# A change to a kernel

A Trainium2 kernel in raw Bass. Each change is traced through the code before it is run; then its result is given, and at the end why.

## The inputs

From the reference program:

~~~python
D_MODEL = 1024
BATCH = 1
SEQ = 2048
DEPTH = 1
ATT_HEADS = 8
ATT_KV_HEADS = 2
HEAD_DIM = 64
ATT_WIDTH = ATT_HEADS * HEAD_DIM
KV_WIDTH = ATT_KV_HEADS * HEAD_DIM
IDX_HEADS = 8
IDX_DIM = 64
TOPK_MAX = 256
Q_BLOCK = 128
ROPE_THETA = 500000.0
ROPE_FRACTION = 4
HG_HEADS = 4
HG_KDIM = 128
HG_VDIM = 128
HG_FWIDTH = HG_HEADS * HG_KDIM
HG_WIDTH = HG_HEADS * HG_VDIM
CHUNK = 64
MIX_WIDTH = ATT_WIDTH + HG_WIDTH
D_FF = ((-(-8 * D_MODEL // 3) + 255) // 256) * 256
NORM_EPS = 1e-6
IN_SPLITS = (ATT_WIDTH, KV_WIDTH, KV_WIDTH, IDX_HEADS * IDX_DIM, IDX_DIM, IDX_HEADS,
             HG_FWIDTH, HG_FWIDTH, HG_WIDTH, HG_WIDTH)
IN_WIDTH = sum(IN_SPLITS)
kernel_name = "hymba_dsa_hgrn2_sandwich_layer"
_drawn_inputs = setup_inputs
def setup_inputs(seed: int = 0) -> dict:
    key = jax.random.key(seed)
    ks = jax.random.split(key, 13)
    f32 = jnp.float32
    def w(k, shape, fan_in):
        return jax.random.normal(k, shape, f32) * (fan_in ** -0.5)
    def gain(k, shape):
        return 1.0 + 0.02 * jax.random.normal(k, shape, f32)
    return {
        "x": jax.random.normal(ks[0], (BATCH, SEQ, D_MODEL), f32),
        "norm_pre_mix": gain(ks[1], (DEPTH, D_MODEL)),
        "w_in": w(ks[2], (DEPTH, D_MODEL, IN_WIDTH), D_MODEL),
        "w_out": w(ks[3], (DEPTH, MIX_WIDTH, D_MODEL), MIX_WIDTH),
        "norm_post_mix": gain(ks[4], (DEPTH, D_MODEL)),
        "hg_lower_bound": jax.random.normal(ks[5], (DEPTH + 1, HG_FWIDTH), f32),
        "hg_out_norm": gain(ks[6], (DEPTH, HG_WIDTH)),
        "norm_pre_ffn": gain(ks[7], (DEPTH, D_MODEL)),
        "w_gate": w(ks[8], (DEPTH, D_MODEL, D_FF), D_MODEL),
        "w_up": w(ks[9], (DEPTH, D_MODEL, D_FF), D_MODEL),
        "w_down": w(ks[10], (DEPTH, D_FF, D_MODEL), D_FF),
        "norm_post_ffn": gain(ks[11], (DEPTH, D_MODEL)),
    }
def setup_inputs(seed=0):
    import zlib
    import numpy as np
    out = dict(_drawn_inputs(seed))
    spreads = {}
    factors = {'norm_post_mix': 3.496,
     'hg_out_norm': 3.459,
     'norm_pre_ffn': 3.443,
     'norm_post_ffn': 4.894}
    for name, (base, spread) in spreads.items():
        noise = np.random.default_rng([zlib.crc32(name.encode()), seed]).standard_normal(out[name].shape)
        drawn = base * np.exp(spread * noise) if base else spread * noise
        out[name] = __import__('jax').numpy.asarray(drawn.astype(out[name].dtype))
    for name, factor in factors.items():
        out[name] = (out[name] * factor).astype(out[name].dtype)
    return out
~~~

## The kernel

This version passes the check below. Parts that the changes do not touch are left out, as marked.

~~~python
from contextlib import ExitStack
import numpy as np
import concourse.bass as bass
from concourse import mybir
F32 = mybir.dt.float32
F32R = mybir.dt.float32r
BF16 = mybir.dt.bfloat16
ALU = mybir.AluOpType
ACT = mybir.ActivationFunctionType
AX_X = mybir.AxisListType.X
P = 128
T, D = 2048, 1024
NB = T // P
KD = D // P
HEADS, KV, HD = 8, 2, 64
GROUP = HEADS // KV
ATT = HEADS * HD
IH = 8
TOPK = 256
HG, HK = 4, 128
# ... lines 21 to 23 left out
ROPE = 8
THETA = 500000.0
SPLITS = (512, 128, 128, 512, 64, 8, 512, 512, 512, 512)
Q0, K0, V0, QI0, KI0, WI0, HQ0, HF0, HI0, HG0 = [sum(SPLITS[:n]) for n in range(10)]
IN_W = sum(SPLITS)
CHUNKS = [(HQ0 + 342 * n, 342) for n in range(5)] + [(HQ0 + 1710, 338)] + [(338 * n, 338) for n in range(4)]
# ... lines 30 to 33 left out
IDX_SCALE = (IH ** -0.5) * (HD ** -0.5)
# ... lines 35 to 40 left out
SB = 512
NS = T // SB
TS = SB // P
def shape_constants():
    t = np.arange(P)
    ident = np.eye(P, dtype=np.float32)
# ... lines 47 to 59 left out
    rope = np.stack([np.cos(ang), np.sin(ang)], 1).astype(np.float32)
    rope = np.ascontiguousarray(rope.reshape(NB, P, 2, half).transpose(1, 0, 2, 3))
    return dict(c_ident=ident, c_sums=sums, c_pick=pick, c_causal=causal, c_rope=rope)
class Carried:
    def __init__(self, nc, ctx):
        def sb(name, shape):
            return ctx.enter_context(nc.sbuf_tensor(name, shape, F32))
# ... lines 67 to 91 stand in the diff
              (3, AT_COLS), (1, AT_COLS)]
    chunks = [(s, col) for s, cols in PASSES for col in cols]
# ... lines 94 to 114 left out
    with ExitStack() as ctx:
        def sb(name, shape, dt=F32):
            return ctx.enter_context(nc.sbuf_tensor(name, shape, dt))
        def psum(name, shape):
            return ctx.enter_context(nc.psum_tensor(name, shape, F32))
        def sem(name):
            return ctx.enter_context(nc.semaphore("p_" + name))
# ... lines 122 to 129 left out
        ident = kept.ident
        ss = sb("ss_p", [P, 4])
        var = sb("var_p", [P, 4])
        rstd = sb("rstd_p", [P, 4])
        mhalf = sb("mhalf_p", [P, HG])
# ... lines 135 to 139 left out
        row = sb("row_h", [P, 2, IN_W - HQ0])
# ... lines 141 to 172 left out
        row_in = [sem("row_in0"), sem("row_in1")]
# ... lines 174 to 177 left out
        stored = [sem("stored0"), sem("stored1")]
        pool_step, dve_step = sem("pool_step"), sem("dve_step")
        bounds_step, sums_ready = sem("bounds_step"), sem("sums_ready")
        sa_full, sa_free_act, sa_free_dve = sem("sa_full"), sem("sa_free_act"), sem("sa_free_dve")
# ... lines 182 to 207 left out
        def pair(key):
            return SA[:, use[key] % 2, :]
# ... lines 210 to 215 left out
        def wait_pair_full(eng, key):
            eng.wait_ge(sa_full, use[key] + 1)
        def linker(eng, step):
            count = [0]
            def link(ins):
                count[0] += 1
                ins.then_inc(step, 1)
                eng.wait_ge(step, count[0])
            return link
        def heads(ap, n=HG):
            return ap.rearrange("p (h t) -> p h t", h=n)
# ... lines 227 to 245 left out
            def store(n):
                sp.wait_ge(staged, n + 2)
                c0, w = CHUNKS[chunks[chunk_of(n)][1]]
                t = 4 * chunks[chunk_of(n)][0] + n % 4
                rows = proj_d[t * P:(t + 2) * P, c0:c0 + w].rearrange("(i p) e -> p i e", p=P)
                sp.dma_start(rows, stage[:, n // 2 % 2, :, 0:w]).then_inc(stored[n // 2 % 2], 16)
# ... lines 252 to 441 left out
        def _(dve):
# ... lines 443 to 565 left out
            for b in range(NB):
# ... lines 567 to 591 left out
                new_state(b)
# ... lines 593 to 599 stand in the diff
        def _(pe):
            t = nc.tensor
            def turn(i):
# ... lines 603 to 716 left out
HID = 5
# ... lines 718 to 724 stand in the diff
    FIRST_TWO = min(b for b in range(NB) if pairs_of(b) == 2)
# ... lines 726 to 740 left out
    for s in range(NS):
# ... lines 742 to 750 left out
        first = [("up", s, 0, m, half, part) for part in range(2) for m in range(2) for half in range(2)]
# ... lines 752 to 863 left out
    for s in range(-1, NS - 1):
# ... lines 865 to 867 left out
        last = at["out", s + 1, 0, 0, 0] - 1
# ... lines 869 to 875 left out
        for k in window:
            so_far += weight[k]
            first = done
# ... lines 879 to 883 left out
    with ExitStack() as ctx:
        def sb(name, shape, dt=F32):
            return ctx.enter_context(nc.sbuf_tensor(name, shape, dt))
        def sb_two(name, shape, raw_name, raw_shape):
            at = -(-nc.sbuf_base // 32) * 32
            rounded = sb(name, shape, F32R)
            return rounded, nc.alloc_sbuf_tensor_at(raw_name, raw_shape, F32, offset=at)
        def psum(name, shape):
            return ctx.enter_context(nc.psum_tensor(name, shape, F32))
# ... lines 893 to 901 stand in the diff
        bias = sb("bias", [P, 2, T], BF16)
# ... lines 903 to 915 left out
        top8 = sb("top8", [P, 8])
# ... lines 917 to 927 stand in the diff
        h_lo = sb("h2_lo", [P, KD, SB], F32R)
        share_a = nc.alloc_sbuf_tensor_at("share_a", [P, 2, D], F32, offset=h_at + 4 * KD // 2 * SB)
        share_b = nc.alloc_sbuf_tensor_at("share_b", [P, 2, D], F32, offset=h_at + 4 * KD * SB + 4 * KD // 2 * SB)
        w_two, w_land = sb_two("wd", [P, RING, 2, SB], "wd_land", [P, RING, 2, SB])
        w_hi, w_lo, w_raw = w_two[:, :, 0, :], w_two[:, :, 1, :], w_land[:, :, 1, :]
        hid, tile = sb_two("hid", [P, HID, 2, SB], "tile", [P, HID, D])
# ... lines 934 to 961 stand in the diff
        w_hi_ready, w_lo_ready = sem("w_hi_ready"), sem("w_lo_ready")
# ... lines 963 to 978 left out
        use, reader, pt_order, idx_order, hi_order = {}, [], {}, {}, {}
# ... lines 980 to 1016 left out
        TAIL = (done, len(items))
        enter_items(*TAIL)
        def pair(key):
            return SA[:, use[key] % 2, :]
        def rows_of(key):
            return HD if key[0] == "keys" else P
# ... lines 1023 to 1025 left out
        for key in hi_order:
            highs_upto.append((highs_upto[-1] if highs_upto else 0) + (1 if key[0] == "keys" else 2))
        pair_read = []
        counts = {"act": 0, "dve": 0}
        for key in use:
# ... lines 1031 to 1037 stand in the diff
                counts[who] += 1
                pair_read.append((sa_free_act if who == "act" else sa_free_dve, counts[who]))
        def wait_pair_read(eng, n):
            eng.wait_ge(*pair_read[n])
        def wait_pair_free(eng, key):
            if use[key] >= 2:
                wait_pair_read(eng, use[key] - 2)
        def wait_pair_full(eng, key):
            eng.wait_ge(sa_full, use[key] + 1)
        def wait(eng, semaphore, value):
            if value > 0:
                eng.wait_ge(semaphore, value)
        def wait_piece(eng, x):
            eng.wait_ge(piece_done, done_count[x])
# ... lines 1052 to 1063 left out
        LAST_STEP = len(items) + 4
        def linker(eng, step):
            count = [0]
            def link(ins):
                count[0] += 1
                ins.then_inc(step, 1)
                eng.wait_ge(step, count[0])
            return link
        def heads(ap, n):
            return ap.rearrange("p (h t) -> p h t", h=n)
# ... lines 1074 to 1083 left out
        def wait_summed(eng, s, i):
            if added_later(s):
                eng.wait_ge(share_added, TS * (s - 1) + i + 1)
            else:
# ... lines 1088 to 1107 stand in the diff
                    wait_piece(sp, items[unit_last[u - RING]])
                if u - RING in stored_no:
                    sp.wait_ge(split_stored[u % RING], 16 * stored_no[u - RING])
                if u not in split_no:
                    first = keeper(u)
                    sp.wait_ge(split_stored[first % RING], 16 * stored_no[first])
                    at = kept_at[(kind,) + units[u][2:]]
                    sp.dma_start(w_two[:, u % RING].bitcast(F32), split_d[at]).then_inc(w_in[u % RING], 16)
                    return
                to = w_raw[:, u % RING, :]
                if kind == "up":
                    f, m, half = units[u][2:]
                    c0 = m * D + half * SB
# ... lines 1121 to 1136 left out
            def store_part(s, i):
                t = TS * s + i
                wait_piece_read(sp, ("part", s, 1, 1, i))
                sp.dma_start(x1_d[t * P:(t + 1) * P, :], acc[:, i, :]).then_inc(part_stored[i], 16)
            def load_part(s, i):
                t = TS * s + i
                if s == LAST:
                    wait_pair_full(sp, ("att", NB - 1, HEADS - 1, pairs_of(NB - 1) - 1))
# ... lines 1145 to 1148 left out
                sp.wait_ge(part_stored[i], 16 * s)
# ... lines 1150 to 1156 stand in the diff
            def load_x(s, i):
                t = TS * s + i
                sp.dma_start(tile[:, X_HOME[i], :], a["x"][0, t * P:(t + 1) * P, :]).then_inc(x_in[i], 16)
            def load_back(s, i):
                t = TS * s + i
                sp.wait_ge(x1_stored[i], 16 * (s + 1))
                sp.dma_start(tile[:, BACK_HOME[i], :], x1_d[t * P:(t + 1) * P, :]).then_inc(back_in[i], 16)
            def store_x1(s, i):
                t = TS * s + i
                sp.wait_ge(x1_ready, t + 1)
                sp.dma_start(x1_d[t * P:(t + 1) * P, :], acc_of(s)[:, i, :]).then_inc(x1_stored[i], 16)
# ... lines 1168 to 1175 left out
            def after(n):
# ... lines 1177 to 1231 left out
            for u in range(RING):
                if u == 2:
                    load_halves(EARLY[0])
                if u == 4:
# ... lines 1236 to 1266 stand in the diff
                sp.wait_ge(x1_stored[i], 16 * NS)
                sp.wait_ge(out_stored[i], 16 * NS)
        @block.gpsimd
# ... lines 1270 to 1285 stand in the diff
            def root(n):
# ... lines 1287 to 1292 left out
                g.tensor_tensor(rstd[:, c], var[:, c], mhalf[:, 0:1], ALU.pow).then_inc(rstd_ready, 1)
            def step(n):
                for what, back, ends in (("mix", 2, last_out), ("x1", 4, last_out), ("ff", 2, last_down)):
                    if ends(n - back):
                        s, i = item_at(n - back)[1], item_at(n - back)[4]
                        root(root_no(s, what, i))
            def fill(key):
                for n in range(*fills.get(key, (0, 0))):
# ... lines 1301 to 1307 stand in the diff
                fill(("s", b))
                for h in range(HEADS):
                    if h == HEADS - 2:
# ... lines 1311 to 1320 left out
        def _(act):
            s_ = nc.scalar
            def high(key):
                what, b = key
# ... lines 1325 to 1328 left out
                else:
                    to, scale = (qT, -SM_SCALE) if what == "q" else (qiT, 1.0)
                    for odd in range(2):
                        of = heads(pair(key)[odd * HD:(odd + 1) * HD, 0:4 * P], 4)
# ... lines 1333 to 1353 left out
            def softmax(b, h):
                if pairs_of(b) == 2:
                    act.wait_ge(nmx_ready, HEADS * (b - FIRST_TWO) + h + 1)
                else:
                    wait_pair_read(act, use["att", b, h, 0])
                pr = prob[:, h % 2, 0:NK(b)]
                s_.activation(pr, pr, ACT.Exp, bias=nmx[:, h:h + 1], scale=-1.0,
                              accum_out=den[:, h:h + 1]).then_inc(prob_ready, 1)
            def turned_probs(b, h, p):
                wait_pair_full(act, ("pT", b, h, p))
                for c in range(2 * p, min(2 * p + 2, NCH(b))):
                    w = min(512, NK(b) - 512 * c)
# ... lines 1366 to 1375 stand in the diff
            def square(n, i):
                wait(act, ss_ready, n - 1)
                wait(act, rstd_ready, n - 11)
                s_.activation(act_up[:, n % 2, :].bitcast(BF16), acc_of(n // 12)[:, i, :], ACT.Square, scale=D ** -0.5,
                              accum_out=ss[:, n % 12:n % 12 + 1]).then_inc(ss_ready, 1)
# ... lines 1381 to 1406 left out
            def step(n):
                x, y = item_at(n), item_at(n - 1)
                if y[0] in ("part", "out", "down") and read_by(y) == "act":
                    evict(y)
                if ends_up(y, 0):
                    tanh(y)
                if last_out(n - 2):
                    s, i = item_at(n - 2)[1], item_at(n - 2)[4]
                    wait_summed(act, s, i)
                    square(root_no(s, "mix", i), i)
                if last_out(n - 4):
                    s, i = item_at(n - 4)[1], item_at(n - 4)[4]
                    act.wait_ge(x1_ready, TS * s + i + 1)
                    square(root_no(s, "x1", i), i)
                if last_down(n - 2):
                    s, i = item_at(n - 2)[1], item_at(n - 2)[4]
                    wait_piece_read(act, item_at(n - 2))
                    square(root_no(s, "ff", i), i)
                if x[0] == "half":
                    turned_high(x, HALF_AT[x[1]], HALF_AT[x[1]] + KD // 2)
                if x[0] == "turn":
                    turned_high(x, 0, KD // 2)
                if x[0] == "gap":
                    if x[2] == 0:
                        wait_summed(act, x[1], TS - 1)
                    turned_high(x, 0, KD)
                for u in splits_at.get(n, []):
                    split_unit(u)
            def fill(key):
                for n in range(*fills.get(key, (0, 0))):
                    step(n)
            for key in openings(-1, 0):
# ... lines 1439 to 1444 stand in the diff
                        fill(("i", b, c, h))
                softmax(b, 0)
                fill(("s", b))
                for h in range(HEADS):
                    for key in openings(b, h):
# ... lines 1450 to 1457 stand in the diff
                    if pairs_of(b) == 2:
                        turned_probs(b, h, 1)
                        fill(("C", b, h))
# ... lines 1461 to 1466 stand in the diff
        def _(dve):
# ... lines 1468 to 1475 left out
            def low(key):
                what, b = key
# ... lines 1478 to 1571 left out
            def scores(b, h):
                back = HEADS * b + h - 2
                if back >= 0:
                    bb, hh = divmod(back, HEADS)
                    wait_pair_full(dve, ("pT", bb, hh, pairs_of(bb) - 1))
                dve.wait_ge(bias_ready, b + 1)
                for p in range(pairs_of(b)):
# ... lines 1579 to 1582 left out
                    least = mnp[:, h, p:p + 1] if pairs_of(b) == 2 else nmx[:, h:h + 1]
                    v.tensor_tensor_reduce(prob[:, h % 2, cols], pair(key)[:, 0:w], bias[:, b % 2, cols], 1.0,
                                           -TAKEN, ALU.add, ALU.min, least).then_inc(sa_free_dve, 1)
# ... lines 1586 to 1597 stand in the diff
            def turned_low(x, k0, k1):
                dve.wait_ge(h_hi_ready, h_order[x] + 1)
                tok = slice(x[2] * P, (x[2] + 1) * P)
                v.tensor_tensor(h_lo[:, k0:k1, tok], heads(turned_at(x), k1 - k0),
# ... lines 1602 to 1621 left out
            def add_piece(x):
                kind, s, g, half, i = x
# ... lines 1624 to 1661 left out
            def step(n):
                x, y, z = item_at(n), item_at(n - 1), item_at(n - 2)
                if y[0] in ("out", "down") and read_by(y) == "dve":
                    add_piece(y)
                if last_out(n - 1) and added_later(y[1]):
                    add_share(y[1], y[4])
                if ends_up(y, 1):
                    hidden(y)
                if ends_up(z, 0):
                    gate(z)
                if x[0] == "half":
                    turned_low(x, HALF_AT[x[1]], HALF_AT[x[1]] + KD // 2)
                if x[0] == "turn":
                    turned_low(x, 0, KD // 2)
                if last_out(n - 5):
                    norm_x1(item_at(n - 5)[1], item_at(n - 5)[4])
                if x[0] == "gap":
                    turned_low(x, 0, KD)
                if last_out(n - 3):
                    add_mix(item_at(n - 3)[1], item_at(n - 3)[4])
                for u in splits_at.get(n - 1, []):
                    split_unit(u)
                if last_down(n - 4):
                    finish(item_at(n - 4)[1], item_at(n - 4)[4])
# ... lines 1686 to 1691 left out
            for b in range(NB):
# ... lines 1693 to 1721 stand in the diff
            t = nc.tensor
            taken = []
            def take(key):
                assert use[key] == len(taken), key
                taken.append(key)
                wait_pair_free(pe, key)
# ... lines 1728 to 1739 stand in the diff
                t.matmul(to, q[:, 0], k, start=True, stop=False)
# ... lines 1741 to 1757 left out
            def turn_probs(b, h, p):
                key = ("pT", b, h, p)
                if p == 0:
                    pe.wait_ge(prob_ready, HEADS * b + h + 1)
                take(key)
                for j in range(min(8, b + 1 - 8 * p)):
                    last = t.transpose(pair(key)[:, j * P:(j + 1) * P], prob[:, h % 2, (8 * p + j) * P:(8 * p + j + 1) * P],
# ... lines 1765 to 1782 stand in the diff
                elif piece[x] >= 3:
                    wait_piece_read(pe, pieces[piece[x] - 3])
                for k in range(KD if x[0] == "gap" else KD // 2):
                    last = t.transpose(turned_at(x)[:, k * P:(k + 1) * P], rows[:, k * P:(k + 1) * P], ident[:])
                last.then_inc(sa_full if x[0] == "gap" else piece_done, 1)
            def item(n):
# ... lines 1789 to 1854 left out
            for b in range(NB):
                if 2 <= b + 1 < NB:
                    wait_pair_read(pe, use["keys", b + 1])
                    pe.wait_ge(doubled["qi"], b)
# ... lines 1859 to 1870 stand in the diff
                        open_split(key)
# ... lines 1872 to 1874 left out
                    if NCH(b) == 1:
                        turn_probs(b, h, 0)
                        if h >= 1:
# ... lines 1878 to 1890 stand in the diff
    return np.concatenate([w[:, :, c:c + n].reshape(P, KD * n) for c, n in CHUNKS], 1)
# ... lines 1892 to 1894 left out
def build(nc, a, out):
    proj_d = nc.dram_tensor("proj_d", [T, IN_W], F32, kind="Internal").ap()
    mix_d = nc.dram_tensor("mix_d", [T, D], F32, kind="Internal").ap()
    ctx = ExitStack()
    kept = Carried(nc, ctx)
# ... lines 1900 to 1906 stand in the diff
def kernel(**inputs):
# ... lines 1908 to 1924 left out
~~~

## The check

Each version is built for the chip and then run in the instruction-level simulator with its race detector on. The run must end, and the outputs must be finite and agree with the reference within bounds. A version can fail by a data race, a semaphore race, a deadlock, NaN or inf, wrong values, a read of memory that it has not written, or a refusal by the build. The simulator fills memory that was never written with NaN and refuses most reads of bytes that still belong to an earlier tile.

## Change 1, to the kernel above

~~~diff
--- before.py
+++ after.py
@@ -67,25 +67,25 @@
         self.ident = sb("ident", [P, P])
         self.causal = sb("causal", [P, P])
         self.rope = sb("rope", [P, T // P, 2, ROPE])
+        xt_at = -(-nc.sbuf_base // 32) * 32
         self.xt = sb("xt", [P, 3, D])
         flat = self.xt.rearrange("p n d -> p (n d)")
         self.row = flat[:, 0:2 * HQ0].rearrange("p (n d) -> p n d", n=2)
-        self.rt = flat[:, 2 * HQ0:2 * HQ0 + 4 * (KV + HEADS) * ROPE].rearrange("p (n h d) -> p n h d", n=4, d=ROPE)
+        self.values = [nc.alloc_sbuf_tensor_at(f"values{n + 1}", [P, 4, P], F32R, offset=xt_at + 4 * (HQ0 + 4 * P * n))
+                       for n in range(3)]
+        self.small = flat[:, HQ0 + 12 * P:3 * D]
         self.const_in = ctx.enter_context(nc.semaphore("c_const_in"))
         self.row_in = [ctx.enter_context(nc.semaphore(f"c_row_in{n}")) for n in range(2)]
-def turned_rows(g, eng, link, kept, rt, b):
-    eng.wait_ge(kept.row_in[b % 2], 16 * (b // 2 + 1))
-    r = kept.row[:, b % 2, :]
-    for c0, n_heads in ((Q0, HEADS + KV), (QI0, IH + 1)):
-        x = r[:, c0:c0 + n_heads * HD].rearrange("p (h d) -> p h d", d=HD)
-        x1, x2 = x[:, :, 0:ROPE], x[:, :, ROPE:2 * ROPE]
-        cos = kept.rope[:, b, 0:1, :].broadcast_to([P, n_heads, ROPE])
-        sin = kept.rope[:, b, 1:2, :].broadcast_to([P, n_heads, ROPE])
-        for n, (xx, cs) in enumerate(((x1, cos), (x2, sin), (x2, cos), (x1, sin))):
-            last = g.tensor_tensor(rt[:, n, 0:n_heads, :], xx, cs, ALU.mult)
-        link(last)
-        g.tensor_tensor(x1, rt[:, 0, 0:n_heads, :], rt[:, 1, 0:n_heads, :], ALU.subtract)
-        link(g.tensor_tensor(x2, rt[:, 2, 0:n_heads, :], rt[:, 3, 0:n_heads, :], ALU.add))
+def turn_heads(g, link, kept, rt, r, b, c0, n_heads):
+    x = r[:, c0:c0 + n_heads * HD].rearrange("p (h d) -> p h d", d=HD)
+    x1, x2 = x[:, :, 0:ROPE], x[:, :, ROPE:2 * ROPE]
+    cos = kept.rope[:, b, 0:1, :].broadcast_to([P, n_heads, ROPE])
+    sin = kept.rope[:, b, 1:2, :].broadcast_to([P, n_heads, ROPE])
+    for n, (xx, cs) in enumerate(((x1, cos), (x2, sin), (x2, cos), (x1, sin))):
+        last = g.tensor_tensor(rt[:, n, 0:n_heads, :], xx, cs, ALU.mult)
+    link(last)
+    g.tensor_tensor(x1, rt[:, 0, 0:n_heads, :], rt[:, 1, 0:n_heads, :], ALU.subtract)
+    return g.tensor_tensor(x2, rt[:, 2, 0:n_heads, :], rt[:, 3, 0:n_heads, :], ALU.add)
 def project_hgrn_phase(nc, a, proj_d, mix_d, kept):
     HG_COLS, AT_COLS = list(range(NH_IN)), list(range(NH_IN, NC_IN))
     PASSES = [(0, HG_COLS), (0, AT_COLS), (1, HG_COLS), (2, HG_COLS), (2, AT_COLS), (3, HG_COLS),
@@ -593,7 +593,10 @@
                 dense(slot_end(b, 7), slot_end(b, 8))
             dve.wait_ge(kept.const_in, 2 * 16)
             scratch = decay[:].rearrange("p a m t -> p (a m t)")[:, 0:4 * (KV + HEADS) * ROPE]
-            turned_rows(v, dve, link, kept, scratch.rearrange("p (n h d) -> p n h d", n=4, d=ROPE), 0)
+            scratch = scratch.rearrange("p (n h d) -> p n h d", n=4, d=ROPE)
+            dve.wait_ge(kept.row_in[0], 16)
+            for c0, n_heads in ((Q0, HEADS + KV), (QI0, IH + 1)):
+                link(turn_heads(v, link, kept, scratch, kept.row[:, 0, :], 0, c0, n_heads))
             hgrn_half(NB - 1)
             dense(begin[NB], NPROD)
         @block.tensor
@@ -718,7 +721,7 @@
 NU = 2 * 4 + 4 * NF + 2 * NF
 RING = 8
 SPLIT_KEPT = (1, 2, 3)
-def mixer_phase(nc, a, proj_d, mix_d, x1_d, split_d, out, kept):
+def mixer_phase(nc, a, proj_d, mix_d, x1_d, split_d, v_d, out, kept):
     NK = lambda b: (b + 1) * P
     NCH = lambda b: -(-NK(b) // 512)
     pairs_of = lambda b: -(-NK(b) // 1024)
@@ -893,9 +896,15 @@
         def sem(name):
             return ctx.enter_context(nc.semaphore("m_" + name))
         ident, causal, row = kept.ident, kept.causal, kept.row
-        wis = sb("wis", [P, 2, IH])
+        small_at = [0]
+        def small(n):
+            small_at[0] += n
+            return kept.small[:, small_at[0] - n:small_at[0]]
+        wis = small(2 * IH).rearrange("p (n h) -> p n h", n=2)
         KT, acc_last = sb_two("KT", [P, 3, T], "acc_last", [P, 6, D])
-        V = sb("V", [P, NB, KV * HD])
+        V0_4 = sb("V0_4", [P, 4, P], F32R)
+        rt = sb("rt", [P, 4, IH + 1, ROPE])
+        v_stage = sb("v_stage", [P, KV, 2, HD], F32R)
         qT = sb("qT", [P, 2, HEADS, P], F32R)
         qiT = sb("qiT", [P, 2, IH, P], F32R)
         score = sb("score", [P, T + 8])
@@ -917,11 +926,12 @@
         want8 = sb("want8", [P, 8])
         use8 = sb("use8", [P, 8], mybir.dt.uint8)
         prob = sb("prob", [P, 2, T])
-        mnp = sb("mnp", [P, HEADS, 2])
-        nmx = sb("nmx", [P, HEADS])
-        den = sb("den", [P, HEADS])
-        rden = sb("rden", [P, HEADS])
-        pT = sb("pT", [P, 2, 512])
+        mnp = small(2 * HEADS).rearrange("p (h n) -> p h n", n=2)
+        nmx, den, rden = small(HEADS), small(HEADS), small(HEADS)
+        folded = small(HD)
+        pT = sb("pT", [P, 2, 4, 2, P], F32R)
+        oT = sb("oT", [P, P])
+        att = sb("att", [P, 2 * HD])
         rel = prob[:, 0, :].rearrange("p (n k) -> p n k", n=2)
         h_at = -(-nc.sbuf_base // 32) * 32
         h_hi = sb("h2_hi", [P, KD, SB], F32R)
@@ -934,28 +944,30 @@
         act_up = sb("act_up", [P, 2, SB])
         acc = sb("acc", [P, TS, D])
         gain = sb("gain", [P, D])
-        ss = sb("ss_d", [P, 12])
-        var = sb("var_d", [P, 12])
-        rstd = sb("rstd_d", [P, 12])
-        mhalf = sb("mhalf_d", [P, 1])
+        ss, var, rstd, mhalf = small(12), small(12), small(12), small(1)
         SA = psum("SA", [P, 2, 1024])
         SC = psum("SC", [P, 512])
         PJ = psum("PJ_d", [P, 3, 512])
         row_in = kept.row_in
         pool_step, dve_step = sem("pool_step"), sem("dve_step")
         iota_ready = sem("iota_ready")
-        rows_ready, value0_ready = sem("rows_ready"), sem("value0_ready")
+        rest_in, q_in = sem("rest_in"), sem("q_in")
+        rest_ready, q_ready = sem("rest_ready"), sem("q_ready")
+        value0_ready, v_staged, v_stored = sem("value0_ready"), sem("v_staged"), sem("v_stored")
+        v_in = [sem(f"v_in{n}") for n in range(4)]
+        folded_ready = sem("folded_ready")
         hi_out = sem("hi_out")
         doubled = {"q": sem("q_doubled"), "qi": sem("qi_doubled")}
         sa_full = sem("sa_full")
-        sa_free_act, sa_free_dve, pt_ready = sem("sa_free_act"), sem("sa_free_dve"), sem("pt_ready")
+        sa_free_act, sa_free_dve, pt_ready, pt_low = sem("sa_free_act"), sem("sa_free_dve"), sem("pt_ready"), sem("pt_low")
         rel_read = sem("rel_read")
         bias_ready = sem("bias_ready")
         mid_ready, counted = sem("mid_ready"), sem("counted")
         left_ready, left_max = sem("left_ready"), sem("left_max")
         nmx_ready, prob_ready = sem("nmx_ready"), sem("prob_ready")
         pv_done = sem("pv_done")
-        att_half = sem("att_half")
+        ot_half, ot_ready, ot_turned = sem("ot_half"), sem("ot_ready"), sem("ot_turned")
+        att_ready = sem("att_ready")
         stored = sem("stored")
         piece_done, pj_act, pj_dve = sem("piece_done"), sem("pj_act"), sem("pj_dve")
         w_in = [sem(f"w_in{n}") for n in range(RING)]
@@ -1031,7 +1043,7 @@
             who = reader[use[key]]
             if who == "pt":
                 _, b, h, p = key
-                pair_read.append((pt_ready, pt_order[b, h, min(2 * p + 1, NCH(b) - 1)] + 1))
+                pair_read.append((pt_low, pt_order[b, h, min(2 * p + 1, NCH(b) - 1)] + 1))
             elif who == "h":
                 pair_read.append((h_lo_ready, h_order[key] + 1))
             else:
@@ -1088,20 +1100,71 @@
                 wait_piece_read(eng, ("out", s, 0, 1, i))
         def root_no(s, what, i):
             return 12 * s + root_order.index((what, i))
-        def mix_slot(b):
-            return (pt_order[b + 1, 0, 0] + 1) % 2 if b + 1 < NB else 0
+        def has_idx(b):
+            return 2 <= b + 1 < NB
+        def row_of(b):
+            return row[:, 1 if b == 1 else 0, :]
+        v_tiles = [V0_4] + kept.values
+        def v_home(b, g, kb):
+            if b <= 1:
+                return 0, g * (b + 1) + kb
+            if b <= 3:
+                return g, kb
+            return kb // 4, kb % 4
+        def values_of(b, g, kb):
+            n, k = v_home(b, g, kb)
+            return v_tiles[n][:, k, :]
+        v_loads, v_loaded, v_before, v_user = [0] * 4, {}, {}, {}
+        for b in range(1, NB):
+            for g in range(KV):
+                for c in range(NCH(b)):
+                    n = v_home(b, g, 4 * c)[0]
+                    v_loads[n] += 1
+                    v_loaded[b, g, c] = (v_in[n], 16 * v_loads[n])
+                    v_before[b, g, c] = v_user.get(n, 0)
+                    if b == 1:
+                        v_loaded[b, g, c] = (v_in[n], 32)
+                        v_before[b, g, c] = pt_order[0, HEADS - 1, 0] + 1
+                for c in range(NCH(b)):
+                    n = v_home(b, g, 4 * c)[0]
+                    v_user[n] = pt_order[b, GROUP * g + GROUP - 1, c] + 1
+        def pairs_turned(b, h):
+            first = 2 if NCH(b) > 1 else 3
+            return [(h - first) // 2] if h >= first and (h - first) % 2 == 0 else []
         block = ctx.enter_context(nc.Block())
         @block.sync
         def _(sp):
-            def load_att(b):
-                if b >= 2:
-                    wait_pair_full(sp, ("q", b - 2))
+            def load_rest(b):
+                wait_pair_full(sp, ("keys", 0 if b == 2 else b - 1))
                 if b == 2:
                     sp.wait_ge(value0_ready, 1)
-                sp.dma_start(row[:, b % 2, 0:HQ0], proj_d[b * P:(b + 1) * P, 0:HQ0]).then_inc(row_in[b % 2], 16)
-            def store(b):
-                sp.wait_ge(att_half, b + 1)
-                sp.dma_start(mix_d[b * P:(b + 1) * P, 0:ATT], pT[:, mix_slot(b), :]).then_inc(stored, 16)
+                else:
+                    sp.wait_ge(v_staged, b - 1)
+                sp.dma_start(row[:, 0, K0:HQ0], proj_d[b * P:(b + 1) * P, K0:HQ0]).then_inc(rest_in, 16)
+            def load_q(b):
+                wait_pair_full(sp, ("q", 0 if b == 2 else b - 1))
+                sp.dma_start(row[:, 0, 0:K0], proj_d[b * P:(b + 1) * P, 0:K0]).then_inc(q_in, 16)
+            def store_values(b):
+                if b == 0:
+                    sp.wait_ge(value0_ready, 1)
+                    of = V0_4[:, 0:KV, :].bitcast(F32)
+                else:
+                    sp.wait_ge(v_staged, b)
+                    of = v_stage[:].bitcast(F32).rearrange("p g n d -> p g (n d)")
+                sp.dma_start(v_d[:, :, b, :].rearrange("g p d -> p g d"), of).then_inc(v_stored, 16)
+            def load_values(b, g):
+                sp.wait_ge(v_stored, 16 * (b + 1))
+                if b == 2:
+                    wait_pair_full(sp, ("q", 1))
+                for c in range(NCH(b)):
+                    if v_before[b, g, c]:
+                        sp.wait_ge(pv_done, v_before[b, g, c])
+                    last = min(4 * c + 4, b + 1)
+                    n, k = v_home(b, g, 4 * c)
+                    sp.dma_start(v_tiles[n][:, k:k + last - 4 * c, :].bitcast(F32), v_d[g, :, 4 * c:last, :]).then_inc(v_loaded[b, g, c][0], 16)
+            def store(b, j):
+                sp.wait_ge(att_ready, HEADS // 2 * b + j + 1)
+                sp.dma_start(mix_d[b * P:(b + 1) * P, 2 * HD * j:2 * HD * (j + 1)], att[:]).then_inc(stored, 16)
             def load_unit(u):
                 kind = units[u][0]
                 if u >= RING:
@@ -1150,7 +1213,7 @@
                 sp.dma_start(to, x1_d[t * P:(t + 1) * P, :]).then_inc(part_in[i], 16)
             def load_mix(s, i):
                 t = TS * s + i
-                sp.wait_ge(stored, 16 * (t + 1))
+                sp.wait_ge(stored, 16 * HEADS // 2 * (t + 1))
                 if s == 0:
                     wait_piece(sp, ("half", EARLY[-1], TS - 1))
                 sp.dma_start(tile[:, mix_home(i), 0:ATT], mix_d[t * P:(t + 1) * P, 0:ATT]).then_inc(mix_in[i % 2], 16)
@@ -1236,31 +1299,48 @@
                     load_halves(EARLY[1])
                 load_unit(u)
             for b in range(NB):
+                if 1 <= b < NB - 1:
+                    store_values(b + 1)
                 if b + 2 < NB:
-                    load_att(b + 2)
+                    load_rest(b + 2)
+                if 1 <= b < NB - 1:
+                    load_q(b + 1)
                 if b >= 1:
-                    store(b - 1)
-                if b == TS:
-                    wait_piece(sp, ("turn", 0, 1))
-                    load_mix(0, 3)
-                for c in range(pairs_of(b + 1) if 2 <= b + 1 < NB else 0):
+                    for g in range(KV if b < TS else 1):
+                        load_values(b, g)
+                for c in range(pairs_of(b + 1) if has_idx(b) else 0):
                     for h in range(IH):
                         fill(("i", b, c, h))
+                        if c == 0 and h == 0:
+                            store(b - 1, HEADS // 2 - 1)
+                            if b == TS:
+                                wait_piece(sp, ("turn", 0, 1))
+                                load_mix(0, 3)
                 fill(("s", b))
+                if b == NB - 1:
+                    store(b - 1, HEADS // 2 - 1)
                 for h in range(HEADS):
+                    if b == 0 and h == GROUP:
+                        store_values(0)
+                        store_values(1)
+                    if b >= TS and h == GROUP:
+                        load_values(b, 1)
                     if h == HEADS - 2:
                         fill(("O", b, 0))
                     for name in "ABC"[0:1 + pairs_of(b)]:
                         fill((name, b, h))
-            store(NB - 1)
+                    for j in pairs_turned(b, h):
+                        store(b, j)
+            after(TAIL[0])
+            store(NB - 1, HEADS // 2 - 1)
             load_mix(NS - 1, 3)
-            for n in range(*TAIL):
+            for n in range(TAIL[0] + 1, TAIL[1]):
                 after(n)
             store_out(NS - 1, 0)
             load_back(NS - 1, 3)
             for i in range(1, TS):
                 store_out(NS - 1, i)
-            sp.wait_ge(stored, 16 * NB)
+            sp.wait_ge(stored, 16 * HEADS // 2 * NB)
             for r in range(RING):
                 sp.wait_ge(split_stored[r], 16 * users[r])
             for i in range(TS):
@@ -1270,16 +1350,33 @@
         def _(pool):
             g = nc.gpsimd
             link = linker(pool, pool_step)
-            def prep(b):
-                turned_rows(g, pool, link, kept, kept.rt, b)
-                r = row[:, b % 2, :]
+            def split_values(to, r):
+                raw = r[:, V0:V0 + KV * HD].rearrange("p (g d) -> p g d", d=HD)
+                link(g.tensor_copy(to[:, :, 0, :], raw))
+                return g.tensor_tensor(to[:, :, 1, :], raw, to[:, :, 0, :].bitcast(F32), ALU.subtract)
+            def prep_rest(b):
+                r = row_of(b)
+                if b == 1:
+                    pool.wait_ge(kept.row_in[1], 16)
+                else:
+                    pool.wait_ge(rest_in, 16 * (b - 1))
+                link(turn_heads(g, link, kept, rt, r, b, K0, KV))
+                link(turn_heads(g, link, kept, rt, r, b, QI0, IH + 1))
                 if b >= 4:
                     pool.wait_ge(rel_read, idx_order[b - 2, pairs_of(b - 2) - 1, IH - 1] + 1)
-                g.tensor_copy(V[:, b, :], r[:, V0:V0 + KV * HD])
-                g.tensor_scalar(wis[:, b % 2, :], r[:, WI0:WI0 + IH], IDX_SCALE, None, ALU.mult)\
-                    .then_inc(rows_ready, 1)
-            g.tensor_copy(V[:, 0, :], row[:, 0, V0:V0 + KV * HD]).then_inc(value0_ready, 1)
-            prep(1)
+                g.tensor_scalar(wis[:, b % 2, :], r[:, WI0:WI0 + IH], IDX_SCALE, None, ALU.mult).then_inc(rest_ready, 1)
+                if b >= 2:
+                    pool.wait_ge(v_stored, 16 * b)
+                split_values(v_stage, r).then_inc(v_staged, 1)
+            def prep_q(b):
+                if b >= 2:
+                    pool.wait_ge(q_in, 16 * (b - 1))
+                turn_heads(g, link, kept, rt, row_of(b), b, Q0, HEADS).then_inc(q_ready, 1)
+            of_0 = V0_4[:, 0:KV, :].rearrange("p g (n d) -> p g n d", n=2)
+            split_values(of_0, row_of(0)).then_inc(value0_ready, 1)
+            g.tensor_tensor(folded, ident[:, 0:HD], ident[:, HD:P], ALU.add).then_inc(folded_ready, 1)
+            prep_rest(1)
+            prep_q(1)
             link(g.memset(mhalf[:], -0.5))
             g.iota(iota8[:], [[1, 8]], base=0, channel_multiplier=0,
                    allow_small_or_imprecise_dtypes=True).then_inc(iota_ready, 1)
@@ -1301,7 +1398,9 @@
                     step(n)
             for b in range(NB):
                 if b + 2 < NB:
-                    prep(b + 2)
+                    prep_rest(b + 2)
+                if 1 <= b < NB - 1:
+                    prep_q(b + 1)
                 for c in range(pairs_of(b + 1) if 2 <= b + 1 < NB else 0):
                     for h in range(IH):
                         fill(("i", b, c, h))
@@ -1366,10 +1465,14 @@
                     m = pt_order[b, h, c]
                     if m >= 2:
                         act.wait_ge(pv_done, m - 1)
-                    if b >= 1 and m - pt_order[b, 0, 0] < 2 and m % 2 == mix_slot(b - 1):
-                        act.wait_ge(stored, 16 * b)
-                    s_.activation(pT[:, m % 2, 0:w], pair(("pT", b, h, p))[:, 512 * (c % 2):512 * (c % 2) + w], ACT.Copy)\
-                      .then_inc(pt_ready, 1)
+                    of = pair(("pT", b, h, p))[:, 512 * (c % 2):512 * (c % 2) + w]
+                    s_.activation(pT[:, m % 2, 0:w // P, 0, :], heads(of, w // P), ACT.Copy).then_inc(pt_ready, 1)
+            def copy_low_output(b, h):
+                n = HEADS * b + h
+                act.wait_ge(pv_done, pt_order[b, h, NCH(b) - 1] + 1)
+                if n >= 1:
+                    act.wait_ge(ot_turned, n)
+                s_.activation(oT[:], SC[:, P:2 * P], ACT.Copy).then_inc(ot_half, 1)
             def split_unit(u):
                 act.wait_ge(w_in[u % RING], 16 * (u // RING + 1))
                 s_.activation(w_hi[:, u % RING, :], w_raw[:, u % RING, :], ACT.Copy).then_inc(w_hi_ready, 1)
@@ -1439,6 +1542,8 @@
                 high(key)
             double(-1, 0)
             for b in range(NB):
+                if b >= 1:
+                    copy_low_output(b - 1, HEADS - 1)
                 for c in range(pairs_of(b + 1) if 2 <= b + 1 < NB else 0):
                     for h in range(IH):
                         idx(b + 1, c, h)
@@ -1450,8 +1555,12 @@
                         high(key)
                         if key[0] == "qi":
                             fill(("O", b, 0))
+                    if NCH(b) > 1 and h >= 1:
+                        copy_low_output(b, h - 1)
                     fill(("A", b, h))
                     turned_probs(b, h, 0)
+                    if NCH(b) == 1 and h >= 1:
+                        copy_low_output(b, h - 1)
                     fill(("B", b, h))
                     if h + 1 < HEADS:
                         softmax(b, h + 1)
@@ -1461,6 +1570,7 @@
                     for k in search(b, h, "B"):
                         count(b + 1, k)
                     double(b, h)
+            copy_low_output(NB - 1, HEADS - 1)
             for n in range(TAIL[0], LAST_STEP):
                 step(n)
         @block.vector
@@ -1586,12 +1696,25 @@
                 if pairs_of(b) == 2:
                     wait_pair_read(dve, use[key])
                     v.tensor_tensor(nmx[:, h:h + 1], mnp[:, h, 0:1], mnp[:, h, 1:2], ALU.min).then_inc(nmx_ready, 1)
-            def attention_half(b):
-                dve.wait_ge(pv_done, pt_order[b, HEADS - 1, NCH(b) - 1] + 1)
-                link(v.reciprocal(rden[:], den[:]))
-                v.tensor_tensor(pT[:, mix_slot(b), :].rearrange("p (h d) -> p h d", d=HD),
-                                SC[:].rearrange("p (h d) -> p h d", d=HD),
-                                rden[:].unsqueeze(2).broadcast_to([P, HEADS, HD]), ALU.mult).then_inc(att_half, 1)
+            def turned_probs_low(b, h, p):
+                for c in range(2 * p, min(2 * p + 2, NCH(b))):
+                    w = min(512, NK(b) - 512 * c)
+                    m = pt_order[b, h, c]
+                    dve.wait_ge(pt_ready, m + 1)
+                    of = pair(("pT", b, h, p))[:, 512 * (c % 2):512 * (c % 2) + w]
+                    to = pT[:, m % 2, 0:w // P]
+                    v.tensor_tensor(to[:, :, 1, :], heads(of, w // P), to[:, :, 0, :].bitcast(F32), ALU.subtract).then_inc(pt_low, 1)
+            def add_output(b, h):
+                dve.wait_ge(ot_half, HEADS * b + h + 1)
+                v.tensor_tensor(oT[:], SC[:, 0:P], oT[:], ALU.add).then_inc(ot_ready, 1)
+            def attention_pair(b, j):
+                n = HEADS * b + 2 * j
+                dve.wait_ge(ot_turned, n + 2)
+                if n:
+                    dve.wait_ge(stored, 16 * (n // 2))
+                link(v.reciprocal(rden[:, 2 * j:2 * j + 2], den[:, 2 * j:2 * j + 2]))
+                v.tensor_tensor(att[:].rearrange("p (h d) -> p h d", d=HD), SC[:, 2 * P:3 * P].rearrange("p (h d) -> p h d", d=HD),
+                                rden[:, 2 * j:2 * j + 2].unsqueeze(2).broadcast_to([P, 2, HD]), ALU.mult).then_inc(att_ready, 1)
             def split_unit(u):
                 dve.wait_ge(w_hi_ready, split_no[u] + 1)
                 v.tensor_tensor(w_lo[:, u % RING, :], w_raw[:, u % RING, :], w_hi[:, u % RING, :].bitcast(F32), ALU.subtract).then_inc(w_lo_ready, 1)
@@ -1693,29 +1816,45 @@
                 if b == 1:
                     dve.wait_ge(iota_ready, 1)
                 if b >= 1:
-                    attention_half(b - 1)
-                for c in range(pairs_of(b + 1) if 2 <= b + 1 < NB else 0):
+                    add_output(b - 1, HEADS - 1)
+                    dve.wait_ge(bias_ready, b + 1)
+                for c in range(pairs_of(b + 1) if has_idx(b) else 0):
                     for h in range(IH):
                         accumulate(b + 1, c, h)
+                        if c == 0 and h == 0:
+                            attention_pair(b - 1, HEADS // 2 - 1)
                         fill(("i", b, c, h))
                 scores(b, 0)
+                if b == NB - 1:
+                    attention_pair(b - 1, HEADS // 2 - 1)
                 fill(("s", b))
                 for h in range(HEADS):
                     if h + 1 < HEADS:
                         scores(b, h + 1)
+                    if NCH(b) > 1 and h >= 1:
+                        add_output(b, h - 1)
                     for key in openings(b, h):
                         low(key)
                         if key[0] == "qi":
                             fill(("O", b, 0))
                     fill(("A", b, h))
+                    for j in pairs_turned(b, h):
+                        attention_pair(b, j)
+                    turned_probs_low(b, h, 0)
+                    if NCH(b) == 1 and h >= 1:
+                        add_output(b, h - 1)
                     for k in search(b, h, "A"):
                         topk_part(b + 1, k)
                     fill(("B", b, h))
+                    if pairs_of(b) == 2:
+                        turned_probs_low(b, h, 1)
                     for k in search(b, h, "B"):
                         topk_part(b + 1, k)
                     fill(("C", b, h))
-            attention_half(NB - 1)
-            for n in range(TAIL[0], LAST_STEP):
+            add_output(NB - 1, HEADS - 1)
+            step(TAIL[0])
+            attention_pair(NB - 1, HEADS // 2 - 1)
+            for n in range(TAIL[0] + 1, LAST_STEP):
                 step(n)
         @block.tensor
         def _(pe):
@@ -1728,12 +1867,12 @@
             def open_split(key):
                 what, b = key
                 if b >= 1:
-                    pe.wait_ge(rows_ready, b)
+                    pe.wait_ge(q_ready if what == "q" else rest_ready, b)
                 first = ((K0, K0 + HD, KI0) if what == "keys" else
                          [(Q0 if what == "q" else QI0) + j * P for j in range(HEADS // 2)])
                 take(key)
                 for h, c0 in enumerate(first):
-                    last = t.transpose(pair(key)[0:rows_of(key), h * P:(h + 1) * P], row[:, b % 2, c0:c0 + rows_of(key)],
+                    last = t.transpose(pair(key)[0:rows_of(key), h * P:(h + 1) * P], row_of(b)[:, c0:c0 + rows_of(key)],
                                        ident[:])
                 last.then_inc(sa_full, 1)
             def two_passes(to, q, k):
@@ -1765,18 +1904,31 @@
                                        ident[:])
                 last.then_inc(sa_full, 1)
             def values(b, h, p):
-                g = h // GROUP
+                g, n = h // GROUP, HEADS * b + h
                 for c in range(2 * p, min(2 * p + 2, NCH(b))):
                     m = pt_order[b, h, c]
-                    pe.wait_ge(pt_ready, m + 1)
+                    pe.wait_ge(pt_low, m + 1)
                     if m == 0:
                         pe.wait_ge(value0_ready, 1)
-                    if b >= 1 and h == 0 and c == 0:
-                        pe.wait_ge(att_half, b)
+                    if b >= 1 and h % GROUP == 0:
+                        pe.wait_ge(*v_loaded[b, g, c])
+                    if n >= 1 and c == 0:
+                        pe.wait_ge(ot_ready, n)
+                    if n >= 2 and c == 0:
+                        pe.wait_ge(att_ready, n // 2)
                     for kb in range(4 * c, min(4 * c + 4, b + 1)):
-                        last = t.matmul(SC[:, h * HD:(h + 1) * HD], pT[:, m % 2, (kb % 4) * P:(kb % 4 + 1) * P],
-                                        V[:, kb, g * HD:(g + 1) * HD], start=(kb == 0), stop=(kb == b))
+                        last = t.matmul(SC[:, 0:2 * P], values_of(b, g, kb),
+                                        pT[:, m % 2, kb % 4].rearrange("p n t -> p (n t)"), start=(kb == 0), stop=(kb == b))
                     last.then_inc(pv_done, 1)
+            def turn_output(b, h):
+                n = HEADS * b + h
+                pe.wait_ge(ot_ready, n + 1)
+                if n == 0:
+                    pe.wait_ge(folded_ready, 1)
+                if n >= 2:
+                    pe.wait_ge(att_ready, n // 2)
+                t.matmul(SC[:, 2 * P + n % 2 * HD:2 * P + (n % 2 + 1) * HD], oT[:], folded, start=True, stop=True)\
+                 .then_inc(ot_turned, 1)
             def turn(x, rows):
                 if x[0] == "gap":
                     take(x)
@@ -1859,12 +2011,18 @@
                     for c in range(pairs_of(b + 1)):
                         for h in range(IH):
                             idx(b + 1, c, h)
+                            if c == 0 and h == 0:
+                                turn_output(b - 1, HEADS - 1)
                             fill(("i", b, c, h))
                 wait_pair_read(pe, use["keys", b])
                 pe.wait_ge(doubled["q"], b + 1)
                 scores(b, 0)
+                if b == NB - 1:
+                    turn_output(b - 1, HEADS - 1)
                 fill(("s", b))
                 for h in range(HEADS):
+                    if NCH(b) == 1 and h >= 2:
+                        turn_output(b, h - 2)
                     if h + 1 < HEADS:
                         scores(b, h + 1)
                     for key in openings(b, h):
@@ -1878,13 +2036,18 @@
                             values(b, h - 1, 0)
                         fill(("B", b, h))
                         if h == HEADS - 1:
+                            turn_output(b, h - 1)
                             values(b, h, 0)
                         continue
                     for p in range(pairs_of(b)):
                         turn_probs(b, h, p)
+                        if p == 0 and h >= 1:
+                            turn_output(b, h - 1)
                         fill(("BC"[p], b, h))
                         values(b, h, p)
-            for n in range(*TAIL):
+            item(TAIL[0])
+            turn_output(NB - 1, HEADS - 1)
+            for n in range(TAIL[0] + 1, TAIL[1]):
                 item(n)
 def layout_in(w_in):
     w = w_in.reshape(KD, P, IN_W).transpose(1, 0, 2)
@@ -1900,7 +2063,8 @@
     project_hgrn_phase(nc, a, proj_d, mix_d, kept)
     x1_d = nc.dram_tensor("x1_d", [T, D], F32, kind="Internal").ap()
     split_d = nc.dram_tensor("split_d", [NU, P, 2, SB], F32, kind="Internal").ap()
-    mixer_phase(nc, a, proj_d, mix_d, x1_d, split_d, out, kept)
+    v_d = nc.dram_tensor("v_d", [KV, P, NB, P], F32, kind="Internal").ap()
+    mixer_phase(nc, a, proj_d, mix_d, x1_d, split_d, v_d, out, kept)
     ctx.close()
 _INS = ["x", "norm_pre_mix", "w_in", "w_out", "norm_post_mix", "hg_lower_bound", "hg_out_norm",
         "norm_pre_ffn", "w_gu", "w_down", "norm_post_ffn"]
~~~

### Trace

1. The hunks in order.
   - `Carried`: `values1..3` are F32R aliases of `xt`; `small` is its tail; `rt` leaves `xt`.
   - `turn_heads` replaces `turned_rows`, and the phase-1 caller is rewritten.
   - `mixer_phase` takes `v_d`. `wis`, `mnp`, `nmx`, `den`, `rden`, `ss`, `var`, `rstd`, `mhalf` and `folded` move into `small`. `V` goes; `V0_4`, `rt`, `v_stage`, `oT` and `att` arrive; `pT` becomes [P,2,4,2,P] F32R.
   - Semaphores: `rest_in`, `q_in`, `rest_ready`, `q_ready`, `v_*`, `pt_low`, `ot_*`, `att_ready`.
   - `pair_read` uses `pt_low`. SP loads rows in two parts, stores and loads values, and stores `att` per head pair.
   - Pool splits values. ACT copies high probabilities and the low output. DVE makes low probabilities, adds the output and normalises. PE computes the output transposed in `SC[:,0:256]` and turns it into `SC[:,256:384]`.

2. Layout of `xt`. It holds 3·1024 = 3072 floats. HQ0 = 512+128+128+512+64+8 = 1352. Values n sit at 1352+512n, ending at 2888 = HQ0+12P. The tail `small` has 184 floats. Its users are wis 16, mnp 16, nmx/den/rden 24, folded 64 and ss/var/rstd/mhalf 37, together 157. That fits. `kept.row` still spans 0:2704, so row 1 occupies 1352..2703, which overlaps values1, values2 and the start of values3 (2376..2887). Row 1 is therefore usable only for b=1, and `row_of` says exactly that.

3. SBUF growth per partition. Removed: V 8192 bytes, pT 4096, and small tensors (wis 64, mnp 64, nmx/den/rden 96, ss/var/rstd 144, mhalf 4, before padding). Added: V0_4 2048, rt 4·9·8·4 = 1152, v_stage 1024, pT 8192, oT 512, att 512, together 13440. Net growth is about 0.8 KiB; the full total cannot be formed from the printed lines.

4. Does `rt` cover every call? Shape [P,4,9,8]; calls use n_heads 2 (K0), 9 (QI0) and 8 (Q0). All fit. K0 with KV=2 covers K heads only. In phase 1 the scratch holds 10 heads for the HEADS+KV call, and the returned instruction is linked, so the old order is preserved.

5. Is row 0 overwritten too soon? `load_rest(2)` writes row 0 K0:HQ0. It waits for pair ("keys",0), value0_ready, and nothing for ("qi",0). No `idx` runs for blocks 0 and 1: `has_idx` begins with b+1=2, so openings of qi start at block 2. For b≥3, waiting for `keys, b-1` covers qi b-1 if qi opens first. The opening order is in omitted lines. `v_staged ≥ b-1` means rows through b-1 are staged; v_staged counts 1 for prep_rest(1), hence b-1 for block b-1. Staging follows wis in Pool order, but does Pool completion order cover the wis read? `v_staged` comes after `link(g.tensor_copy)`, and the link waits only on the copy. Pool is strict FIFO, so the wis read precedes it.

6. Values loading. Block 1: g=0 and g=1 both land in V0_4, slots 0,1 and 2,3 (v_home g·2+kb). Both await 32 on v_in[0], and v_loads reaches 2 there. `v_before` = pt_order[0,7,0]+1 = 8 for both, so V0_4 is free of block 0's readers. Block 0's values are V0_4[:,0:2]; `store_values(0)` reads them and v_stored ≥ 32 precedes the load.
   Block 2: g=0 goes to tile 0, g=1 to tile 1, with k=0 and 3 slots. v_before for tile 0 is v_user[0], last set by g=1 of block 1, pt_order[1,7,0]+1 = 16. Tile 1 has no user yet; `wait_pair_full(("q",1))` covers row 1 reads by q, and Pool's row-1 reads precede q_ready. The keys of block 1 are read by PE before that, since `keys` opens earlier or in PE order; v_stored ≥ 48 also covers v_staged for block 2.
   Block 4: NCH=2, g=0 goes to tiles 0 and 1, g=1 to the same tiles. For g=1, v_before is pt_order[4,3,c]+1, and `load_values(b,1)` is issued at h==GROUP, after head 3.
   Block 15: tiles 0..3, four slots each. The last chunk of block 4 has 1 slot. Tile 3 is first used at block 12.

7. v_stored is one semaphore for several stores. Stores 0 and 1 are issued consecutively, with no wait for store 0 before store 1. The waits on it are SP's `16*(b+1)` (b=1: 32) and Pool's `16*b` in prep_rest(b), b≥2.
   For b=2 Pool needs 32, which both stores must fill completely. For b=3 it needs 48, with store(2) issued once v_staged ≥ 2, itself after Pool saw 32. Every threshold equals the full total issued so far, so none can be met by a partial mix.

8. Could Pool's wait deadlock? Pool at its b=0 executes prep_rest(2), waiting rest_in 16 and then v_stored 32. SP at b=0: `load_rest(2)`, then fills, and at h==4 `store_values(0)`, `store_values(1)`. Neither store depends on Pool beyond v_staged 1. Pool then waits until SP arrives at h=4, where SP passed `store(0,0)` at pairs_turned(0,3).
   Order in SP for b=0: NCH=1, first=3, so h=3→j0, 5→j1, 7→j2. `store(0,0)` needs att_ready 1. DVE's attention_pair(0,0) needs ot_turned 2, and PE issues turn_output(0,1) at h=3, after turn_output(0,0) at h=2. turn_output(0,0) needs ot_ready 1, from add_output(0,0) at DVE h=1, after turned_probs_low(0,1,0). None needs Pool's prep of block 2. Openings in block 0 are for keys/q of block 1 and qi of 2; qi of 2 waits rest_ready 2, signalled before the v_stored wait.

9. Could rest_ready's position in openings of block 0 block SP? SP's `load_rest(2)` waits ("keys",0), which opens initially. rest_in follows, prep_rest(2) gives rest_ready 2, and PE may open qi 2. But rows of block 1 on PE use `row_of(1)` with rest_ready ≥1 and q_ready ≥1, given before the loop. Closed.

10. Next loads. SP b=1: store_values(2) waits v_staged 2; `load_rest(3)` waits ("keys",2). Keys 2 opens during PE's block 1, according to openings. At SP's b=1 nothing ahead of it is needed by PE to get to keys 2? `load_q(2)` waits ("q",0 if b==2) and is issued after load_rest(3); then load_values(1,0) and (1,1) follow.
   PE's block 1 heads need v_loaded[1,0,0], 32. PE first reaches values(1,0,0) at h=1: for NCH(b)==1 values of head h-1 run in iteration h. The openings of ("keys",2) must come by then. On SP, load_rest(3) → keys 2 full, so keys 2 must open before values(1,0,0). If ("keys",2) opened late in block 1, PE would stop at values(1,0,0) awaiting v_loaded[1,0,0], and SP would wait for keys 2: a cycle.

11. Is the argument `keys, b-1` in load_rest consistent with the loop? For SP b=1 the call is load_rest(3), so `("keys", b-1)` = ("keys",2). PE's sequence for block 1: `if 2 <= b + 1 < NB: wait_pair_read(pe, use["keys", b + 1])` stands at the head of the block loop. At PE b=1 it waits for reads of keys 2, so keys 2 has been taken before block 1 starts, in block 0's openings. The same line shows doubled["qi"] ≥ b. Hence keys b+1 opens during block b-1, and load_rest(b+2) at SP b is satisfied on entry. The cycle does not form.

12. ("q",b+1) opens during block b, since doubled["q"] ≥ b+1 precedes scores(b,0). load_q(2) at SP b=1 waits ("q",0); load_q(3) at b=2 waits ("q",2), opened in block 1. Likewise load_values(2,0) waits ("q",1), opened in block 0. PE in block 1 opens q 2 after q_ready 2, from prep_q(2) at Pool b=1, after prep_rest(3), which needs v_stored 48: store_values(2) is already issued at SP b=1. No cycle.

13. PSUM. SC is one bank of 512 fp32. `values` writes SC[:,0:256] with start on kb==0, and turn_output writes 256..383 with start=True, clearing the bank's bits. Can a turn fall within an open accumulation? With NCH≥2, values(b,h,0) and values(b,h,1) bracket `turn_probs(b,h,1)` and p==1 performs no turn_output; p==0's comes before values(…,0). For NCH==1 a group is one chunk, with stop at kb==b.
   Block transitions: turn_output(b-1,7) falls inside idx (for b = NB-1, after scores(b,0)), after values(b-1,7) finished. For a pair, the second turn clears bits only; data of the first stays. Nothing accumulates onto it.

14. Bank collisions on SC. DVE reads SC[0:128] in add_output, and ACT reads SC[128:256] in copy_low_output after pv_done. DVE waits ot_half, so they are serial. PE values for head n+1 waits ot_ready n+1 → DVE done. turn_output waits ot_ready.
   attention_pair reads SC[256:384]. PE must not write the bank meanwhile: values waits att_ready n//2 for n≥2, and turn_output(n) too. For n odd, n=3, the wait is 1; the pair-0 read happens after ot_turned 2.
   Between turn 1's completion and attention_pair(0), could PE run values or ACT read the bank? For NCH>1: turn_output(b,1) at h=2, then values(b,2) waits att_ready 1. ACT's copy_low_output(b,2) waits for pv_done of head 2, after that. For NCH==1: values(b,h-1) at iteration h; turn_output(b,1) is issued at h=3, before values(b,2), which runs in iteration 3 and waits att_ready 1. Can values(b,1) or ACT's copy of head 1 coincide with turn 1? Turn 1 waits ot_ready 2. ACT's copy of head 2 needs values 2. Closed.

15. Turn against the opposite overlap: values for head 1 (n=1) waits ot_ready 1, and turn 0 comes later on PE. For NCH==1, turn_output(b,h-2) at h=2 reads oT while ACT's copy_low_output(b,1) overwrites oT: it waits ot_turned 1. But ACT reads SC when PE is turning? copy 1 waits ot_turned ≥1, meaning turn 0 completed. DVE add_output(1) follows. Turn 1 waits ot_ready 2. Good.
   h=7 at NCH==1: the `h == HEADS - 1` branch does turn_output(b,6), then values(b,7). values(b,6) ran just before; turn 6 waits ot_ready for n=6. ACT's copy_low_output(b,6) is at iteration h=7 after turned_probs(b,7,0), and needs ot_turned 6: turn 5 issued at h=7. DVE add_output(b,6) follows turned_probs_low(b,7,0). No dependence on values(b,7).

16. attention_pair at DVE for NCH==1: h=3 after fill A, needs ot_turned 2, from PE's turn at the top of h=3, before scores(b,4). ot_turned 2 needs ot_ready 2, from DVE h=2. PE's scores at h=3 wait for free slots from DVE's work at h=2 and earlier. Fine. For NCH>1, attention_pair at h=2 needs turn_output(b,1), issued after turn_probs(b,2,0); that transpose needs a free slot. DVE's add_output(b,1) comes before. The slot is freed by pt_low of earlier pairs, by scores already issued or, where a gap item took it, by h_lo_ready. DVE scores(b,3) precedes, and needs PE's scores(b,3), also earlier on PE. Closed.

17. DVE start of block: new `dve.wait_ge(bias_ready, b + 1)` before accumulate(b+1). bias_ready's producer is in omitted lines; DVE itself waited the same value in scores(b,0). If it is raised by DVE's last topk part or by Pool for block b, it does not depend on this point.
   attention_pair(b-1,3) runs after accumulate(b+1,0,0); PE's turn_output is after idx(b+1,0,0), matching. den of heads 6,7: ACT's softmax(b,h) overwrites den[h] in the next block. softmax(b,6) comes much later than attention_pair(b-1,3). For pair 0, softmax(b+1,0) comes after pair 0 of b. Closed.

18. `att` is single: attention_pair waits stored 16·(n//2), with n=8b+2j, n//2 the prior pair count; SP stores each in order. load_mix waits `16 * HEADS // 2 * (t+1)` = 64(t+1). At b==TS, load_mix(0,3) needs 256 after store(3,3). The thresholds are unambiguous because the next att waits for the previous store.

19. Tail: DVE `step(TAIL[0])` before attention_pair(15,3); PE item(TAIL[0]) then turn_output; SP after(TAIL[0]) then store. Does an item at TAIL[0] need the store? load_mix(3,3) used to precede; now it follows one after(), and DVE's pair follows one step. The items' contents are omitted.
    ACT's copy_low_output(15,7) precedes its steps; PE values(15,7,1) precede item. No backward wait appears.

20. Operand legality. The matmul has V as the F32R stationary operand 128x128 and pT moving 256 wide in F32R, both rounded by producers or by bitcast DMA of already rounded values. V columns are [hi 64 | lo 64]; out rows are d, columns t hi | t lo. oT = hi + lo sums; `folded` = ident[:,0:64]+ident[:,64:128] adds rows d and d+64. The result is [t,64]. SC holds hi·p and lo·p, complete. The turn uses F32 oT with `folded` F32. `folded` is a flat AP and Pool writes it to SBUF; folded_ready is awaited once. ident is read by Pool: its load is awaited where? Pool's first instruction reads row 0, then ident. In phase 1 DVE waits const_in 2·16 and PE uses ident.

21. Does `small` or `values` collide with phase-1 use of `xt`? Pool's writes at mixer start (mhalf, wis, folded at 2888+) follow the block end of phase 1; rows 0 and 1 were already preloaded there, so xt's other uses ended before. The end of a Block is the same boundary as for rt before.
    row_in: the old Pool waited row_in[1] for b=1, still there. For row 0 DVE's phase 1 waited 16.

22. Row 0 RAW on Pool: split_values reads V0 columns of row 0, loaded in phase 1. `v_d` layout is [KV,P,NB,P]: the store uses `v_d[:, :, b, :]` as g p d → p g d, and the load uses v_d[g,:,4c:last,:]. Consistent. DMA of store_values reads v_stage until v_stored; Pool's wait v_stored 16·b before rewriting matches. For b=2, v_stage of block 1 is stored as the second store. Good.

23. pT reuse: ACT writes pT high for m after pv_done m-1, and DVE low waits pt_ready m+1. In NCH==1, PE's turn_probs(b,h) is before values(b,h-1). Slots: pair_read uses pt_low. ACT and DVE both read the same SA bank, ordered by pt_ready. For a two-chunk pair, though, ACT reads chunk 1's bank while DVE reads chunk 0's. Each chunk is 512 wide and SA pairs are 4 KiB, so they are different banks. DVE's prob-buffer wait in scores is unchanged.

24. DVE turned_probs_low for pairs==2 at p=1, chunks 2 and 3: pt_ready m+1; ACT waits pv_done m-1, needing PE's values(b,h,0), which need pt_low from DVE. DVE p=0 low is before `fill B`. turned_probs on ACT for p=1 comes after softmax(b,h+1), whose nmx_ready is given by DVE scores(b,h+1) earlier. No cycle.

25. Weighing. No fault was followed to failure. The riskiest new access is PE's write to bank SC beside DVE's read in `attention_pair`; `pe.wait_ge(att_ready, n // 2)` in both `values` and `turn_output` closes it. Residual risk lies in the omitted openings and the tight SBUF total. The forecast is that the version passes.

Verdict before the run: it passes the check (chance of passing: 72 in 100).

### Result

The version passed the check. It also gave the right result on a Trainium2 chip.

## Why change 1 passed

A near version failed with a data race:

~~~text
RaceCondition: Single-core race (core 0)
WRITE(score) without proper synchronization with prior op READ(score) which is DVE instruction #1115, but this WRITE is only synchronized with DVE instructions through #1114.
Prior Instruction I-16788 : DVE TensorScalarPtr out=[dt.bfloat16@bias_set:[[4096, 128], [1, 384]]] in=[dt.float32@score_set:[[2056, 128], [1, 384]], -200000000000000000000000000000000000000, 1000000000000000000000000000000] op0=AluOpType.is_gt reverse0=False op1=AluOpType.mult reverse1=False apply_transpose=False is_tensor_scalar_addr=False is_scalar_tensor_tensor=False is_tensor_tensor_scan=False negate_second_output=False  update:S[m_bias_ready]++1
[cut]
~~~

From that version to this one:

~~~diff
--- before.py
+++ after.py
@@ -1818,4 +1818,5 @@
                 if b >= 1:
                     add_output(b - 1, HEADS - 1)
+                    dve.wait_ge(bias_ready, b + 1)
                 for c in range(pairs_of(b + 1) if has_idx(b) else 0):
                     for h in range(IH):
~~~

The easiest break is at the start of a block on DVE. The instruction that makes the bias reads `score`, and `accumulate(b + 1, 0, 0)` then overwrites it. The message names the reader: `is_gt` from `score_set` over 384 columns, which is block 2, incrementing `m_bias_ready`. The following write was ordered only through #1114, one short of #1115.

The kernel before this change shows no explicit wait there. Its `attention_half(b - 1)` ran first, and its `link(v.reciprocal(rden[:], den[:]))` made DVE wait for an instruction issued after the reader. The change deletes `attention_half` and puts `attention_pair(b - 1, HEADS // 2 - 1)`, with its own link, after the first `accumulate`. What remains ahead is `add_output`, which waits `ot_half`; that wait does not cover the bias instruction.

The added `dve.wait_ge(bias_ready, b + 1)` does cover it: value 3 at block 2, reached by the reader's own increment. It is the only line by which the near version differs.

The rule comes from the message: here the later DVE write of `score` needs a wait or an explicit drain past the earlier DVE read of the same bytes, and queue order alone is not accepted. The Trainium skill's Vector engine page measures stale same-engine read-after-write. The near version on the chip: not run.

The trace in hindsight. The forecast was right, but the deciding hazard was missed. At the new bias_ready wait, step 17 looked only for a deadlock.

- Step 17: "DVE itself waited the same value in scores(b,0)". That call comes after `accumulate`; earlier scores waited only for b.
- Step 7: "Every threshold equals the full total issued so far". At `load_values(1, g)` the wait is 32 with 48 issued; Pool's earlier wait for 32 makes it safe.
- Step 13: "With NCH≥2, values(b,h,0) and values(b,h,1)". The second exists only for `pairs_of(b) == 2`, NCH≥3.
- Step 15: "turn 0 comes later on PE". `turn_output(b, 0)` precedes `values(b, 1)` in both branches.
- Step 10: "Keys 2 opens during PE's block 1, according to openings". Step 11 refutes this: PE waits for the reads of keys 2 at the head of block 1, so that pair was taken earlier. Step 8's list of the openings in block 0 also leaves keys 2 out, although step 11 places it there.

Steps 5, 9, 17 and 19 rested partly on left-out lines; step 25's "tight SBUF total" was a guess. The pass settles the space doubt and, for the checker, step 20's `ident` question.

To carry over. When a block of code that contains a self-wait such as `link(...)` is removed or moved later on DVE, list every earlier read and later write of one buffer that the wait separated, and find the wait that now separates them.
